# A change to a kernel

A Trainium2 kernel in Tile. Each change is traced through the code before it is run; then its result is given, and at the end why.

## The inputs

From the reference program:

~~~python
D_MODEL = 1024
BATCH = 1
SEQ = 1024
DEPTH = 2
DEC_BATCH = 1
DEC_SEQ = 64
PAST_LEN = 256
CHUNK = 64
N_META = 16
MIX_W = D_MODEL
CONV_W = MIX_W // 4
CONV_K = 3
MLA_HEADS = 8
QK_NOPE = 64
QK_ROPE = 32
V_DIM = 64
MLA_W = MLA_HEADS * V_DIM
Q_LORA = 256
KV_LORA = 128
RWKV_HEAD = 64
RWKV_W = MIX_W - CONV_W - MLA_W
RWKV_HEADS = RWKV_W // RWKV_HEAD
DECAY_LORA = 64
ICLR_LORA = 64
SHIFT_W = 3 * RWKV_W + DECAY_LORA + ICLR_LORA
IN_SPLITS = (CONV_W, CONV_W, CONV_W, CONV_W, Q_LORA, KV_LORA, QK_ROPE, MLA_W, SHIFT_W, RWKV_W)
IN_TOTAL = sum(IN_SPLITS)
IN_OFFSETS = tuple(np.cumsum(IN_SPLITS)[:-1].tolist())
RWKV_OFFSETS = (RWKV_W, 2 * RWKV_W, 3 * RWKV_W, 3 * RWKV_W + DECAY_LORA)
ROPE_BASE = 10000.0
RMS_EPS = 1e-6
GN_EPS = 64e-5
QBLOCK = 128
NEG = -1e30
FAR_CHUNK = 2 ** 30
kernel_name = 'hybrid_conv_mla_rwkv7_stream_step'
~~~

The reference program's inputs, by name, type and shape:

~~~text
x_prompt: float32 [1, 1024, 1024]
x_sample: float32 [1, 64, 1024]
cache_ckv: float32 [2, 1, 256, 128]
cache_krope: float32 [2, 1, 256, 32]
state_conv: float32 [2, 1, 2, 256]
state_shift: float32 [2, 1, 896]
state_wkv: float32 [2, 1, 4, 64, 64]
meta_tokens: float32 [16, 1024]
norm_g: float32 [2, 1024]
w_in: float32 [2, 1024, 3104]
conv_w: float32 [2, 3, 256]
q_norm_g: float32 [2, 256]
w_uq: float32 [2, 256, 768]
kv_norm_g: float32 [2, 128]
w_ukv: float32 [2, 128, 1024]
shift_mu: float32 [2, 896]
decay_w0: float32 [2, 256]
decay_w2: float32 [2, 64, 256]
iclr_a0: float32 [2, 256]
iclr_a2: float32 [2, 64, 256]
key_kk: float32 [2, 256]
key_ka: float32 [2, 256]
bonus_rk: float32 [2, 256]
lnx_w: float32 [2, 256]
lnx_b: float32 [2, 256]
w_out: float32 [2, 1024, 1024]
final_g: float32 [1024]
~~~

## The kernel

This version passes the check below. Parts that the changes do not touch are left out, as marked.

~~~python
from contextlib import ExitStack
import numpy as np
import concourse.bacc as bacc
import concourse.bass as bass
import concourse.tile as tile
from concourse import mybir
from concourse.bass_utils import run_bass_kernel_spmd
F32 = mybir.dt.float32
F32R = mybir.dt.float32r
I32 = mybir.dt.int32
BF16 = mybir.dt.bfloat16
AF = mybir.ActivationFunctionType
ALU = mybir.AluOpType
AX = mybir.AxisListType
DEPTH = 2
# ... lines 16 to 19 left out
DEC = 64
# ... lines 21 to 27 left out
GN = 384
GROUPS = ((0, 336), (336, 384), (720, 384))
# ... lines 30 to 32 left out
BLK = 16
SLOTS = {"x1": (T, 8), "x2": (T, 8), "w": (T, 5), "raw": (1024, 1), "z": (TP, 14), "tp": (TP, 4)}
# ... lines 35 to 61 left out
C_ID, C_BO, C_TRI, C_TRI0, C_X1, C_X2, C_BLK, NCST = 0, 128, 256, 384, 512, 640, 768, 832
# ... lines 63 to 72 left out
class Meter:
# ... lines 74 to 76 left out
        self.seen, self.rings, self.small = {}, {}, False
# ... lines 78 to 105 left out
    def note(self, eng, op, args, kw):
# ... lines 107 to 113 left out
        if eng == "tensor":
# ... lines 115 to 121 left out
            small = l.dtype == F32 and min(size(l), l.shape[0]) == 64
# ... lines 123 to 148 left out
    def last(self, name):
# ... lines 150 to 161 left out
class Net:
    def __init__(self, ctx, tc, nc, I, O, depth):
        self.tc, self.nc, self.I, self.O, self.depth = tc, Meter(nc), I, O, depth
        self.n = 0
        pool = lambda **k: ctx.enter_context(tc.tile_pool(**k))
        self.cp = pool(name="cp", bufs=1)
# ... lines 168 to 172 left out
    def S(self, tag, s, dt=F32):
        w, bufs = SLOTS[tag]
        return self.nc.take(tag, self.sp.tile([128, w], dt, tag=tag, name=self.nm(s), bufs=bufs), bufs)
    def small(self, s, shape, dt=F32, bufs=1, tag=None):
        return self.nc.take(tag or s, self.sp.tile(shape, dt, tag=tag or s, name=self.nm(s), bufs=bufs), bufs)
# ... lines 178 to 247 left out
    def mm(self, out, lhs, rhs, start, stop, group=True):
        self.nc.tensor.matmul(out, lhs, rhs, start=start, stop=stop, skip_group_check=not group)
        self.pump()
    def tr(self, out, src, ident):
        self.nc.tensor.transpose(out, src, ident)
        self.pump()
    def consts(self):
        nc, I = self.nc, self.I
# ... lines 256 to 265 left out
    def c(self, a, n):
        return self.cst[:, a:a + n]
    def params(self, l):
        nc, I = self.nc, self.I
# ... lines 270 to 275 left out
    def lora_weights(self, l):
        nc, I = self.nc, self.I
# ... lines 278 to 285 left out
        nc.scalar.activation(out, ps, AF.Ln, scale=scale, bias=eps)
        nc.scalar.activation(out, out, AF.Exp, scale=-0.5)
    def sigmoid(self, out, src, scale=1.0, nbias=None):
        nc = self.nc
        kw = {} if nbias is None else {"bias": nbias}
        nc.scalar.activation(out, src, AF.Exp, scale=-scale, **kw)
        nc.scalar.activation(out, out, AF.Ln, bias=1.0)
        nc.scalar.activation(out, out, AF.Exp, scale=-1.0)
# ... lines 294 to 297 left out
    def rms_inv(self, tiles, width):
        nc = self.nc
        rs = self.S("tp", "rs")
        for a, n in GROUPS:
            ps = self.psp("ssq")
            q = [self.tmp("sq")[:, :n] for _ in tiles]
# ... lines 304 to 321 left out
        ps = self.psp("ssq")
# ... lines 323 to 331 left out
    def norm(self, out, src, g, b=0, eng=None):
# ... lines 333 to 367 left out
        ps = self.psp("prj")
# ... lines 369 to 380 left out
    def inproj(self, l, h, ms, begin=None, ready=None):
        nc, I, O = self.nc, self.I, self.O
# ... lines 383 to 386 left out
        w, xs = {}, {}
# ... lines 388 to 429 left out
    def inproj_rest(self, l, h):
        nc, I, O = self.nc, self.I, self.O
        gs = list(enumerate(GROUPS))
# ... lines 433 to 443 left out
        rs = self.rms_inv(cq, 256)
        for m in range(2):
            nc.vector.scalar_tensor_tensor(out=cq[m][:, :T], in0=cq[m][:, :T], scalar=self.p(P_QG + m),
                                           in1=rs[:, :T], op0=ALU.mult, op1=ALU.mult)
        self.cq = cq
        rs = self.rms_inv([ckv], 128)
        nc.vector.scalar_tensor_tensor(out=ckv[:, :T], in0=ckv[:, :T], scalar=self.p(P_KVG), in1=rs[:, :T],
                                       op0=ALU.mult, op1=ALU.mult)
# ... lines 452 to 454 left out
        shared, krt = self.S("tp", "kr", F32R), self.S("tp", "krt")
        kr = shared.bitcast(F32)
        for g, (a, n) in gs:
            ps = self.psp("prj")
            for k in range(KT):
                for i in (0, 1) if k == 0 else (1, 0):
                    o, m = ((ps, w[:, k].rearrange("p i c -> p (i c)")), (ps[:64], w[:, k, 0]))[i]
                    self.mm(o[:, :n], m, h[i][k][:, a:a + n], start=k == i == 0, stop=k == KT - 1 and i == 0)
            t, r = krt[:64, a:a + n], kr[:32, a:a + n]
            nc.scalar.activation(t, ps[64:128, :n], AF.Copy)
            nc.vector.tensor_tensor(out=t, in0=ps[:64, :n], in1=t, op=ALU.add)
            self.norm(t, t, g, eng=nc.gpsimd)
            for o, b, e in ((r, 0, 64), (t[0:32], 32, 96)):
                nc.vector.scalar_tensor_tensor(out=o, in0=t[b:b + 32], scalar=1.0 / SCALE,
                                               in1=self.rot[e:e + 32, a:a + n], op0=ALU.mult, op1=ALU.mult)
            nc.vector.tensor_tensor(out=r, in0=r, in1=t[0:32], op=ALU.add)
# ... lines 471 to 473 left out
        nc.sync.dma_start(krc, I["krc"][l])
# ... lines 475 to 478 left out
        for m in range(2):
            xin, u, cv = self.S("tp", "xin"), self.S("tp", "u"), self.S("tp", "cv")
            w = next(self.cols)
            for g, (a, n) in gs:
                nc.scalar.activation(xin[:, a:a + n], self.project(w, h, g)[:, :n], AF.Copy)
# ... lines 484 to 489 left out
            for g, (a, n) in gs:
                ps = self.project(w, h, g)
                for b, e, s in ((a, min(a + n, DEC), 2), (max(a, DEC), a + n, 4)):
                    if e > b:
                        nc.vector.tensor_tensor(out=u[:, b + s:e + s], in0=ps[:, b - a:e - a], in1=xin[:, b:e],
                                                op=ALU.mult)
                yield
            for i, s in enumerate((64, 66 + NMETA + SEQ)):
                nc.sync.dma_start(O["conv"][l, m, i], u[:, s:s + 2])
            for b, e, s in ((0, DEC, 0), (DEC, T, 2)):
                nc.scalar.activation(cv[:, b:e], u[:, b + s:e + s], AF.Copy, scale=self.p(P_CW + 3 * m))
                for j in (1, 2):
                    nc.vector.scalar_tensor_tensor(out=cv[:, b:e], in0=u[:, b + s + j:e + s + j],
                                                   scalar=self.p(P_CW + 3 * m + j), in1=cv[:, b:e],
                                                   op0=ALU.mult, op1=ALU.add)
            for g, (a, n) in gs:
                self.norm(cv[:, a:a + n], cv[:, a:a + n], g, eng=nc.gpsimd)
            w = next(self.cols)
            for g, (a, n) in gs:
                nc.vector.tensor_tensor(out=cv[:, a:a + n], in0=self.project(w, h, g)[:, :n], in1=cv[:, a:a + n],
                                        op=ALU.mult)
                yield
            w = next(self.cols)
            for g, (a, n) in gs:
                t = xin[:, a:a + n]
                self.silu(t, self.project(w, h, g)[:, :n], g)
                nc.vector.tensor_tensor(out=cv[:, a:a + n], in0=cv[:, a:a + n], in1=t, op=ALU.mult)
# ... lines 517 to 519 left out
    def key_tiles(self):
        self.kc = self.S("z", "kc", F32R)[:, :4 * PAST].rearrange("p (j i n) -> p j i n", j=2, i=2)
        self.ka = [[self.S("z", "ka", F32R) for _ in range(2)] for _ in range(2)]
    def value_tiles(self):
        vt = [self.S("x1", "v") for _ in range(2)]
# ... lines 525 to 527 left out
    def attn_shared(self, g):
        nc = self.nc
        for i in range(2):
            for j in range(2):
# ... lines 532 to 536 left out
                nc.scalar.activation(d[64:96], x, AF.Copy)
                nc.vector.tensor_copy(d[96:128], x)
    def attn_load(self, l, pr):
        nc, I = self.nc, self.I
        u = self.small("u", [128, 512], tag=("tri", "lora")[pr % 2])
        w = {"cc": u[:, 0:256], "uk": u[:, 256:384], "uv": u[:, 384:512]}
        nc.sync.dma_start(w["uk"], I["w_uk"][l, :, 128 * pr:128 * (pr + 1)])
        nc.sync.dma_start(w["cc"], I["ckvc"][l])
        nc.sync.dma_start(w["uv"], I["w_uv"][l, :, 128 * pr:128 * (pr + 1)])
        return w
    def attn_load_uq(self, l, pr):
        raw, t = self.S("raw", "uq")[:, 0:512], self.S("w", "uq", F32R)
        self.nc.sync.dma_start(raw, self.I["w_uq"][l, pr])
        self.halves(t[:, 0:512], t[:, 512:1024], raw)
        return t[:, 0:512], t[:, 512:1024]
    def attn_keys(self, w, g):
        a, n = (0, PAST) if g is None else GROUPS[g]
        ps = self.psa("upk", "sc")
        self.mm(ps[:, :n], w["uk"], w["cc"] if g is None else self.ckv[:, a:a + n], start=True, stop=True)
# ... lines 556 to 558 left out
    def attn_values(self, w, b, m):
        cc, ckv = w["cc"], self.ckv
        src = [cc[:, 0:128], cc[:, 128:256], ckv[:, 0:PAD0], ckv[:, DEC:PAD0]]
        src += [ckv[:, PAD0 + 128 * j:PAD0 + 128 * (j + 1)] for j in range(8)]
        ps = self.psa("val", "sc")
        n = src[b].shape[1]
        for i in range(m):
            self.mm(ps[:n, 128 * i:128 * (i + 1)], src[b + i], w["uv"], start=True, stop=True)
        self.evict(self.vs(b, m)[:n], ps[:n, :128 * m])
    def evict(self, out, ps):
        nc = self.nc
        if nc.free["scalar"] < nc.free["vector"] + LEAN:
            nc.scalar.activation(out, ps, AF.Copy)
        else:
            nc.vector.tensor_copy(out, ps)
    def cq_tiles(self):
        self.cqs = [self.S("x1", "cqhi", F32R) for _ in range(2)], [self.S("z", "cqlo", F32R) for _ in range(2)]
# ... lines 576 to 579 left out
    def queries(self, w, q0, n):
        nc, (wh, wl), (ch, cl) = self.nc, w["uq"], self.cqs
        if n > 256:
            hi, lo = (self.S("w", "qa", F32R)[:, :2 * n].rearrange("p (j n) -> p j n", j=2) for _ in range(2))
            v = [self.psa("upq", "sc")[:, :n].unsqueeze(1) for _ in range(2)]
        else:
            hi, lo = self.S("w", "qa", F32R)[:, :1024].rearrange("p (i j n) -> i p j n", i=2, j=2)
            ps = self.psa("upq", "sc").rearrange("p (j n) -> p j n", j=2)
            v = [ps[:, j:j + 1] for j in range(2)]
        for j in range(2):
            for k in range(2):
                c, t = slice(128 * (2 * k + j), 128 * (2 * k + j + 1)), slice(q0, q0 + n)
                for i, (a, b) in enumerate(((wh, ch), (wh, cl), (wl, ch))):
                    self.mm(v[j][:, 0, :], a[:, c], b[k][:, t], start=k == i == 0, stop=k == 1 and i == 2)
        for d, h, x in [(ps, hi, lo)] if n <= 256 else [(v[j], hi[:, j:j + 1], lo[:, j:j + 1]) for j in range(2)]:
            j = d.shape[1]
            t = self.tmp("qt")[:, :j * n].rearrange("p (j n) -> p j n", j=j)
            nc.vector.tensor_tensor(out=t, in0=d, in1=self.rot[:, q0:q0 + n].unsqueeze(1).to_broadcast([128, j, n]), op=ALU.mult)
            nc.scalar.activation(h, t, AF.Copy)
            nc.gpsimd.tensor_tensor(out=x, in0=t, in1=h.bitcast(F32), op=ALU.subtract)
        return hi, lo
    def score(self, ps, q, k, start, stop):
        for i, (a, b) in enumerate(((q[0], k[0]), (q[0], k[1]), (q[1], k[0]))):
            self.mm(ps, a, b, start=start and i == 0, stop=stop and i == 2)
    def attention(self, l):
# ... lines 605 to 608 left out
        at = {x: n for n, x in enumerate(steps)}
        qa, keyed, valued, pt, turned, gates = {}, set(), set(), {}, [], {}
        count = {"scored": 0, "begun": 0, "p": 0, "out": 0, "jobs": 0}
        reached = lambda what, x: (lambda: count[what] >= x)
        def prepare():
# ... lines 614 to 616 left out
            for pr in range(4):
# ... lines 618 to 627 left out
                for g in (None, 0, 1, 2):
                    if pr == 0:
                        self.attn_shared(g)
                    yield reached("scored", at[pr, -1, 0]), w["uk"], w["cc"], "sc"
                    self.attn_keys(w, g)
                    keyed.add((pr, g))
# ... lines 634 to 641 left out
                for x in ((0, 2), (2, 1), (3, 1), (4, 4), (8, 4)):
                    yield reached("out", 5 * pr), w["uv"], "sc"
                    self.attn_values(w, *x)
                    valued.add((pr, x[0]))
                self.valued = pr == 3
                for u in (1, 2, 3):
                    yield (reached("begun", at[pr, u - 1, 0]),)
# ... lines 649 to 651 left out
                if pr < 3:
                    yield (reached("begun", at[pr, 3, 0]),)
                    w = self.attn_load(l, pr + 1)
                    w["uq"] = self.attn_load_uq(l, pr + 1)
        def scores():
            for pr, u, j in steps:
# ... lines 658 to 662 left out
                st = self.small("st", [128, 16], bufs=4)
                out = []
                for i in blocks:
# ... lines 666 to 676 left out
                    for c, (b, e) in enumerate(zip(cuts, cuts[1:])):
                        tag = "sc" if e - b > NMETA else "tr"
# ... lines 679 to 683 left out
                        if u < 0:
                            self.mm(ps[:m, :n], self.hide[:, :m], self.hide[:, 192:192 + n], start=True, stop=False)
                            self.score(ps[:m, 0:PAST], q, [self.kc[:, j, x, :] for x in range(2)], False, False)
                            self.score(ps[:m, PAST:n], q, [x[:, 0:PAD0] for x in ka], False, True)
                        else:
                            last = c == npc - 1
                            self.score(ps[:, :e - b], q, [x[:, DEC + b:DEC + e] for x in ka], True, not last)
                            if last:
                                self.mm(ps[:, e - b - 64:e - b], self.hide[:, 0:128], self.hide[:, 128:192], start=False, stop=True)
                        nc.vector.tensor_reduce(out=nm[:, c:c + 1], in_=ps[:m, :e - b], op=ALU.max, axis=AX.X, negate=True)
# ... lines 694 to 696 left out
                    else:
                        nc.vector.tensor_reduce(out=mi, in_=nm, op=ALU.min, axis=AX.X)
                    p = self.S("x2", "p")[:m]
                    for c, (b, e, ps) in enumerate(pcs):
                        nc.scalar.activation(p[:, b:e], ps[:m, :e - b], AF.Exp, bias=mi, accum_out=sm[:, c:c + 1])
                    if npc > 1:
                        nc.vector.tensor_reduce(out=den, in_=sm[:, :npc], op=ALU.add, axis=AX.X)
                    nc.vector.reciprocal(den, den)
                    if nc.free["gpsimd"] + 1.2e-3 * n + POOL < nc.free["vector"]:
                        nc.gpsimd.tensor_tensor(out=p[:, :n], in0=p[:, :n], in1=den.to_broadcast([m, n]), op=ALU.mult)
                    else:
                        nc.vector.tensor_scalar(p[:, :n], p[:, :n], den, None, op0=ALU.mult)
# ... lines 709 to 719 left out
        def transpose():
            for pr, u in units:
                yield (reached("scored", at[pr, u, 1] + 1),)
                ps2 = [pt[pr, u, j] for j in range(2)]
                q0, n = span(u)
                gates[pr, u] = self.small("gt", [128, 256], bufs=2)
                nc.sync.dma_start(gates[pr, u][:, :n], self.gd[2 + pr, :, q0:q0 + n])
                for js in jobs(u):
                    key = lambda b: (0, 128, PAST)[b] if u < 0 else 0 if b == 3 else NMETA + 128 * (b - 4)
                    yield lambda: len(turned) - count["jobs"] < JOBS, *ps2[0], *ps2[1], "tr"
                    ps = self.psa("tr", "tr")
                    for b, k, c, m, o, _, _ in js:
                        for j, p in enumerate(ps2):
                            for i, x in enumerate(p):
                                if o <= 128 * i:
                                    w, d = x.shape[0], c + j * m + 128 * i - o
                                    self.tr(ps[:k, d:d + w], x[:, key(b):key(b) + k], self.c(C_ID, w)[:w])
                    k, e = js[0][1], max(x[2] + 2 * x[3] for x in js)
                    t = self.small("pt", [128, 512], bufs=JOBS)[:k, :e]
                    self.evict(t, ps[:k, :e])
                    turned.append(t)
                count["p"] -= len(ps2[0]) + len(ps2[1])
        def outputs():
            for pr, u in units:
                todo, po = jobs(u), None
                while todo:
                    size = -(-len(todo) // -(-len(todo) // BATCH))
                    batch, todo = todo[:size], todo[size:]
                    blocks = [b for js in batch for b, *_ in js]
                    yield (lambda: len(turned) >= count["jobs"] + size and all((pr, 4 * (b // 4) if b > 3 else 0 if b < 2 else b) in valued for b in blocks),)
                    ts = turned[count["jobs"]:count["jobs"] + size]
                    yield *ts, *(self.v[b][:k] for js in batch for b, k, *_ in js), *(() if po else ("po",))
                    po = po or self.ps("po", "po")
                    for t, js in zip(ts, batch):
                        for b, k, c, m, o, start, stop in js:
                            for j in range(2):
                                r = slice(64 * j, 64 * j + 64)
                                self.mm(po[r, o:o + m], self.v[b][:k, r], t[:, c + j * m:c + (j + 1) * m], start=start, stop=stop)
                    count["jobs"] += size
                q0, n = span(u)
                yo = self.small("yo", [128, 256], bufs=2)
                nc.vector.tensor_tensor(out=yo[:, :n], in0=po[:, :n], in1=gates[pr, u][:, :n], op=ALU.mult)
                nc.sync.dma_start(self.yd[4 + pr, :, q0:q0 + n], yo[:, :n])
                count["out"] += 1
# ... lines 764 to 770 stand in the diff
                if i:
                    yield (lambda: i - 1 in begun,)
                yield (lambda: {6, p[1], 2 + p[1], 4 + p[1]} <= self.have,)
                yield from self.rwkv_prep(l, i, *p)
                made[i] = self.made
            self.prepped = True
        def scan():
            for i, p in enumerate(parts):
                yield (lambda: i in made,)
                begun.add(i)
                yield from self.rwkv_scan(l, i, *p, *made[i])
                done[i] = self.scanned
        def finish():
            for i, p in enumerate(parts):
# ... lines 785 to 790 stand in the diff
        nc, I, O = self.nc, self.I, self.O
        tag = self.rwkv_tag(i)
        S = lambda s: self.S(tag, s)
        gc = slice(GN * g, GN * (g + 1))
        lora = self.small("lora", [128, 512])[:, :GN]
        nc.sync.dma_start(lora, self.zd[6, :, gc])
        wl = lora[0:64]
        self.sigmoid(wl, wl, 2.0)
        nc.vector.tensor_scalar(wl, wl, 2.0, -1.0, op0=ALU.mult, op1=ALU.add)
        wr = S("wr")
        r, k, v = (wr[:, GN * x:GN * (x + 1)] for x in range(3))
        for x, m in ((k, 2), (r, 0), (v, 4)):
            nc.sync.dma_start(x, self.zd[m + hp, :, gc])
# ... lines 804 to 821 stand in the diff
                    start=True, stop=True)
        nc.vector.tensor_tensor(out=bb.rearrange("p (t f) -> p t f", f=128),
                                in0=ps[:, :GN].rearrange("p (t f) -> p t f", f=128),
                                in1=self.w0b[:, hc].unsqueeze(1).to_broadcast([128, 3, 128]), op=ALU.add)
        self.sigmoid(bb, bb)
        ps = rp("icl")
# ... lines 828 to 835 stand in the diff
        nc.vector.tensor_scalar(rn, ps[:, :GN], 1e-24, None, op0=ALU.max)
        nc.scalar.activation(rn, rn, AF.Ln)
        nc.scalar.activation(rn, rn, AF.Exp, scale=-0.5)
        nc.vector.scalar_tensor_tensor(out=kk, in0=k, scalar=self.p(P_KK + hp), in1=rn, op0=ALU.mult, op1=ALU.mult)
        yield bb, "rw"
        ps = rp("cum")
        for t in range(3):
            tri = self.c(C_TRI0 if g == 0 and t == 0 else C_TRI, 128)
            self.mm(ps[:, 128 * t:128 * (t + 1)], bb[:, 128 * t:128 * (t + 1)], tri, start=True, stop=True)
        nc.scalar.activation(e1, ps[:, :GN], AF.Exp)
# ... lines 846 to 890 stand in the diff
        scr = nc.dram_tensor(f"tri{l}_{g}_{hp}", (3, 6, 8, BLK, BLK), F32).ap()
        nc.sync.dma_start(scr[0].rearrange("t b r k -> (b r) t k"), dg)
# ... lines 893 to 909 stand in the diff
            nc.vector.tensor_tensor(out=tm[:, :n, n + 1:], in0=up[:, :n, n:n + 1].to_broadcast(o), in1=up[:, n:n + 1, n + 1:].to_broadcast(o),
                            op=ALU.mult)
            nc.vector.tensor_tensor(out=up[:, :n, n + 1:], in0=up[:, :n, n + 1:], in1=tm[:, :n, n + 1:], op=ALU.add)
        nc.gpsimd.memset(tri[:, 0].rearrange("p r k -> p (r k)")[:, 0:BLK * BLK:BLK + 1], 1.0)
# ... lines 914 to 920 stand in the diff
        for y, d in ((1, dq), (2, dt)):
# ... lines 922 to 928 stand in the diff
            o = ps[:, :GN].rearrange("p (t n) -> p t n", n=64)
            for t in range(6):
                for c in range(2):
                    self.mm(o[cr(c), t, :], lhs[cr(c), t, :], rhs[cr(c), t, :], start=True, stop=True)
            return o
        mk = lambda i: self.lev[:, i].unsqueeze(1).to_broadcast([128, 6, 64])
        o = prod(A, Tm)
        nc.scalar.activation(Pm, o, AF.Copy)
        yield Pm, "rw"
        oq, ot = prod(Pm, Q), prod(Q, Pm)
        nc.vector.copy_predicated(Q, mk(0), oq)
        nc.vector.copy_predicated(Tm, mk(1), ot)
        yield Q, Tm, "rw"
        lo, hi = slice(0, 32), slice(32, 64)
        rows = lambda c, x: slice(64 * c + x.start, 64 * c + x.stop)
        def block(dst, r, cc, lhs, lc, rhs, k):
            ps = rp("inv")
            o = ps[:, :GN].rearrange("p (t n) -> p t n", n=64)
            for t in range(6):
                for c in range(2):
                    self.mm(o[rows(c, r), t, cc], lhs[rows(c, k), t, lc], rhs[rows(c, k), t, cc], start=True, stop=True)
            nc.scalar.activation(dst[rows(0, r), :, cc], o[rows(0, r), :, cc], AF.Copy)
            nc.vector.tensor_copy(dst[rows(1, r), :, cc], o[rows(1, r), :, cc])
# ... lines 952 to 1012 stand in the diff
                    nc.vector.tensor_scalar(dst[b, b], ps[b, b], dc[b, ci:ci + 1], None, op0=ALU.mult)
                else:
                    nc.vector.scalar_tensor_tensor(out=dst[b, b], in0=ps[b, b], scalar=dc[b, ci:ci + 1], in1=sd[b, b],
                                                   op0=ALU.mult, op1=ALU.add)
# ... lines 1017 to 1048 stand in the diff
        nc.vector.tensor_tensor(out=v6(y), in0=v6(y), in1=b6(1), op=ALU.mult)
        yield y, "rs"
        ps = self.ps("ym", "rs")
        for t in range(3):
            self.tr(ps[:, 128 * t:128 * (t + 1)], y[:, 128 * t:128 * (t + 1)], self.c(C_ID, 128))
        y = fm
        yield (ps,)
        nc.scalar.activation(y, ps[:, :GN], AF.Identity, scale=self.p(P_LW + hp), bias=self.p(P_LB + hp))
        nc.gpsimd.tensor_tensor(out=y, in0=y, in1=bon, op=ALU.add)
        gate = sq
        a, n = GROUPS[g]
        for b, e, s in (((0, PAD0, 0), (PAD0, n, PAD1 - PAD0)) if g == 0 else ((0, n, 0),)):
            nc.sync.dma_start(gate[:, b + s:e + s], self.gd[hp, :, a + b:a + e])
            nc.gpsimd.tensor_tensor(out=y[:, b + s:e + s], in0=y[:, b + s:e + s], in1=gate[:, b + s:e + s], op=ALU.mult)
            nc.sync.dma_start(self.yd[2 + hp, :, a + b:a + e], y[:, b + s:e + s])
    def mix(self, main, side, streams, fill):
        self.solo = self.prepped = self.projected = self.valued = self.queried = self.halved = False
        self.scored = self.steps = self.spent = 0
        streams = [[(), q] for q in streams]
        early = streams[ORDER.index("prepare")]
# ... lines 1069 to 1075 left out
    def half_weight(self, l, m, i):
        raw, t = self.S("raw", "wraw")[:, 0:512], self.S("w", "wo", F32R)
        hi, lo = t[:, 0:512], t[:, 512:1024]
        self.nc.sync.dma_start(raw, self.I["w_out"][l, m, :, 512 * i:512 * (i + 1)])
        self.halves(hi, lo, raw)
        return hi, lo
    def outproj_first(self, l, xres):
# ... lines 1083 to 1086 left out
        for k, (s, t) in enumerate((("tp", "tp"), ("tp", "tp"), ("x1", "x1"), ("x1", "x1"))):
            hi.append(self.S(s, "yhi", F32R))
            lo.append(self.S(t, "ylo", F32R))
            raw = self.S("z", "yraw")[:, :T]
# ... lines 1091 to 1094 left out
        def load(m):
            if m:
                ws[m] = self.half_weight(l, m, 0)
            self.xn.append(self.S("z", "xn"))
            nc.sync.dma_start(self.xn[m][:, :T], xres[m])
        slot = lambda m: m < 4 or m < 6 and self.halved or m == 6 and self.valued or self.queried
        for m in range(KT):
# ... lines 1102 to 1107 left out
            for a, n in GROUPS:
                yield wl, hi[0][:, a:a + n], lo[0][:, a:a + n], "fill", lambda: m < HOLD or self.scored >= HELD
                ps = self.psa("prj", "fill") if self.racing else self.psp("prj")
                for k in range(4):
                    c = slice(128 * k, 128 * (k + 1))
                    for i, (w, x) in enumerate(((wh, hi), (wh, lo), (wl, hi))):
                        if k or i:
                            yield hi[k][:, a:a + n], lo[k][:, a:a + n]
                        self.mm(ps[:, :n], w[:, c], x[k][:, a:a + n], start=k == i == 0, stop=k == 3 and i == 2)
                x = self.xn[m][:, a:a + n]
                nc.vector.tensor_tensor(out=x, in0=ps[:, :n], in1=x, op=ALU.add)
    def outproj(self, l, h):
        nc, xn = self.nc, self.xn
        hi, lo = [self.S("z", "yhi", F32R) for _ in range(4)], [self.S("tp" if k else "z", "ylo", F32R) for k in range(4)]
# ... lines 1122 to 1127 left out
        acc = self.S("z", "acc")
        ws = {}
        def part(m, g, a, n):
            ps = self.psp("prj")
            wh, wl = ws[m]
            for k in range(4):
                c = slice(128 * k, 128 * (k + 1))
                for i, (w, x) in enumerate(((wh, hi), (wh, lo), (wl, hi))):
                    self.mm(ps[:, :n], w[:, c], x[k][:, a:a + n], start=k == i == 0, stop=k == 3 and i == 2)
            x = xn[m][:, a:a + n]
            nc.vector.tensor_tensor(out=x, in0=ps[:, :n], in1=x, op=ALU.add)
# ... lines 1139 to 1141 left out
            if not h and m in SHARED:
                nc.scalar.activation(x, x, AF.Copy, scale=self.p(P_FG + m))
# ... lines 1144 to 1161 left out
    def output(self, x, acc, a, n):
        nc, per = self.nc, min(4, T // n)
        r = acc[:, a:a + n]
        for b in range(0, KT, per):
            ks = range(b, min(b + per, KT))
            out = self.S(("x1", "x2")[b // per % 2], "out")[:, :len(ks) * n].rearrange("p (k n) -> p k n", n=n)
            for k in ks:
                c, o = x[k][:, a:a + n], out[:, k - b, :]
                if k in SHARED:
                    nc.gpsimd.tensor_tensor(out=o, in0=c, in1=r, op=ALU.mult)
                else:
                    nc.vector.scalar_tensor_tensor(out=o, in0=c, scalar=self.p(P_FG + k), in1=r, op0=ALU.mult, op1=ALU.mult)
            nc.sync.dma_start(self.O["y"][b:b + len(ks), :, a:a + n].rearrange("k p n -> p k n"), out)
    def run(self):
        nc, I, O, tc = self.nc, self.I, self.O, self.tc
        nc.scalar.preload_act_table_set("natural_log_exp_and_others")
        x = [self.S("z", "x") for _ in range(KT)]
        acc = self.S("z", "acc")
        self.ones = self.cp.tile([128, 128], F32, name="ones")
        nc.vector.memset(self.ones, 1.0)
        self.eps = self.cp.tile([128, 2], F32, name="eps")
        nc.vector.memset(self.eps[:, 0:1], RMS_EPS)
        nc.vector.memset(self.eps[:, 1:2], GN_EPS)
        def load(g):
            a, n = GROUPS[g]
            for k in range(KT):
                nc.sync.dma_start(x[k][:, a:a + n], I["x"][k, :, a:a + n])
        self.params(0)
        self.cols = self.columns(0)
        next(self.cols)
        load(0)
# ... lines 1193 to 1198 stand in the diff
        h = parts()
        for l in range(self.depth):
            self.yd = nc.dram_tensor(f"yd{l}", (KT, 128, T), F32).ap()
            self.gd = nc.dram_tensor(f"gd{l}", (6, 128, T), F32).ap()
            self.zd = nc.dram_tensor(f"zd{l}", (7, 128, TP), F32).ap()
            self.rs = self.S("w", "rs")
            def begin(g):
                if l == 0:
                    for k in range(KT):
                        self.scaled(h, x[k], k, g)
                    for k in range(KT):
                        self.sumsq(acc, x[k], k, GROUPS[g])
            self.have = set()
            self.inproj(l, h, MIXED[:EARLY], begin, lambda g: self.inv(self.rs, acc, GROUPS[g]))
            self.mix(self.inproj_rest(l, h), self.rwkv(l), self.attention(l), self.outproj_first(l, xres))
            last = l == self.depth - 1
            if not last:
                self.params(l + 1)
                self.lora_weights(l + 1)
                h = parts()
            x, acc = self.outproj(l, None if last else h)
            if not last:
# ... lines 1221 to 1225 left out
def build(tc, nc, I, O, depth=DEPTH):
    with ExitStack() as ctx:
        Net(ctx, tc, nc, I, O, depth).run()
def constants():
# ... lines 1230 to 1247 left out
    cst[:, C_ID:C_ID + 128] = np.eye(128)
    same = (i[:, None] // 64) == (i[None, :] // 64)
# ... lines 1250 to 1254 left out
    up, upi = f[:, None] < n[None, :], f[:, None] <= n[None, :]
    blk = (f[:, None] // BLK) == (n[None, :] // BLK)
    cst[:, C_X1:C_X1 + 64] = up & blk
    cst[:, C_X1 + 64:C_X1 + 128] = upi
    cst[:, C_X2:C_X2 + 64] = up
    cst[:, C_X2 + 64:C_X2 + 128] = upi
    cst[:, C_BLK:C_BLK + 64] = blk
    lev = np.zeros((128, 2, 64), np.int32)
    rb, cb = f[:, None] // BLK, n[None, :] // BLK
# ... lines 1264 to 1266 left out
def pack(a):
    g = {k: np.asarray(v) for k, v in a.items()}
    L = DEPTH
    x = np.concatenate([g["x_sample"][0], g["meta_tokens"], g["x_prompt"][0]], 0)
    cw, ql, kvl, rw = 256, 256, 128, 256
# ... lines 1272 to 1277 left out
    def tiles(w, starts, n=128):
# ... lines 1279 to 1283 left out
    swap = np.concatenate([np.arange(16, 32), np.arange(0, 16)])
    wkr = w_in[:, :, kr:kr + 32]
    wkr = np.concatenate([wkr, wkr[:, :, swap]], 2)
    uq = g["w_uq"].reshape(L, 256, HEADS, NOPE + ROPE)
    rope = uq[..., NOPE:]
    uq = np.concatenate([uq, rope[..., swap]], 3).reshape(L, 2, 128, 4, 2, 128)
# ... lines 1290 to 1292 left out
    fm = lambda v: v.reshape(L, -1, 128).transpose(0, 2, 1)
# ... lines 1294 to 1296 left out
    par = np.concatenate([fm(g["norm_g"]), fm(g["q_norm_g"]), fm(g["kv_norm_g"]), fm(g["shift_mu"]),
                          fm(g["state_shift"][:, 0]), fm(g["iclr_a0"]), fm(g["key_kk"]), fm(g["key_ka"]),
                          fm(g["bonus_rk"]), fm(g["lnx_w"]), fm(g["lnx_b"]), cwt, cst, fg], 2)
    zero = np.zeros_like(g["decay_w2"])
    out = {
# ... lines 1302 to 1307 left out
        "wkv": g["state_wkv"][:, 0].transpose(0, 1, 3, 2).reshape(L, 2, 128, 64),
# ... lines 1309 to 1311 left out
OUTS = {"y": (KT, 128, T), "ckv": (DEPTH, 128, T), "kr": (DEPTH, ROPE, T), "conv": (DEPTH, 2, 2, 128, 2),
        "shift": (DEPTH, 128, 7, 2), "wkv": (DEPTH, 2, 2, 128, 64)}
def unpack(r):
# ... lines 1315 to 1319 left out
    wkv = r["wkv"].reshape(DEPTH, 2, 4, 64, 64).transpose(0, 1, 2, 4, 3)
    return tuple(cc(o) for o in (
        y[PAD0:][None], y[:DEC][None],
        ckv[:, :, DEC:], kr[:, :, DEC:], conv[:, 1][:, None], shift[:, 0][:, None], wkv[:, 0][:, None],
        ckv[:, :, :DEC], kr[:, :, :DEC], conv[:, 0][:, None], shift[:, 1][:, None], wkv[:, 1][:, None]))
def kernel(**inputs):
    arrays = pack(inputs)
    nc = bacc.Bacc("TRN2", target_bir_lowering=False, num_devices=1, dynamic_dma_scratch_size=1024)
    I = {k: nc.dram_tensor(k, v.shape, mybir.dt.from_np(v.dtype), kind="ExternalInput").ap() for k, v in arrays.items()}
    O = {k: nc.dram_tensor("o_" + k, s, F32, kind="ExternalOutput").ap() for k, s in OUTS.items()}
    with tile.TileContext(nc) as tc:
        build(tc, nc, I, O)
    r = run_bass_kernel_spmd(nc, [arrays], core_ids=[0])
    return unpack({k: np.asarray(r.results[0]["o_" + k]) for k in OUTS})
~~~

## The check

Each version is built for the chip and then run in the instruction-level simulator with its race detector on. The run must end, and the outputs must be finite and agree with the reference within bounds. A version can fail by a data race, a semaphore race, a deadlock, NaN or inf, wrong values, a read of memory that it has not written, or a refusal by the build. The simulator fills memory that was never written with NaN and refuses most reads of bytes that still belong to an earlier tile. Tile gives a tile its slot at its first write; tiles of one tag take their slots in the order in which the code first writes them, while other ready work may be reordered; a deadlock over slots is found when the kernel is built.

## Change 1, to the kernel above

~~~diff
--- before.py
+++ after.py
@@ -764,7 +764,6 @@
         return [locals()[x]() for x in ORDER]
     def rwkv(self, l):
         parts = [(g, hp) for hp in range(2) for g in range(3)]
-        self.state = [None, None]
         made, begun, done = {}, set(), {}
         def prep():
             for i, p in enumerate(parts):
@@ -785,6 +784,9 @@
                 yield (lambda: i in done and ("gate", p[1]) in self.have,)
                 yield from self.rwkv_finish(l, *p, *done[i])
         return [finish(), scan(), prep()]
+    def state_tile(self):
+        self.turns_of_state += 1
+        return self.states[self.turns_of_state % len(self.states)]
     def rwkv_tag(self, i):
         return "z"
     def rwkv_prep(self, l, i, g, hp):
@@ -804,18 +806,22 @@
         yield lora, k, "rw"
         rp = lambda s: self.ps(s, "rw")
         hc = slice(128 * hp, 128 * hp + 128)
-        wa, wb = S("wa"), S("wb")
-        e1, e2, a = (wa[:, GN * x:GN * (x + 1)] for x in range(3))
-        ar = wb[:, 0:2 * GN].rearrange("p (i t) -> p i t", i=2)
-        kk, rn, bb = wb[:, 0:GN], wb[:, GN:2 * GN], wb[:, 2 * GN:3 * GN]
+        wa, wq, wx = S("wa"), S("wq"), S("wx")
+        third = lambda w, x: w[:, GN * x:GN * (x + 1)]
+        e1, e2, a = (third(wa, x) for x in range(3))
+        kk, rn, bb = third(wq, 0), third(wq, 1), third(wx, 2)
         ch = lambda x: x.rearrange("p (c t) -> p c t", t=64)
-        wt = S("wt")
-        tm = [wt[:, GN * i:GN * (i + 1)] for i in range(3)]
-        def turned(d, src):
+        pair = lambda x: x.rearrange("p (t c n) -> p t c n", c=2, n=64)
+        cs = lambda t, c: slice(128 * t + 64 * c, 128 * t + 64 * c + 64)
+        cr = lambda c: slice(64 * c, 64 * c + 64)
+        def turned(src):
             ps = rp("tm")
             for t in range(3):
-                self.tr(ps[:, 128 * t:128 * (t + 1)], src[:, 128 * t:128 * (t + 1)], self.c(C_ID, 128))
-            nc.scalar.activation(d, ps[:, :GN], AF.Copy)
+                self.tr(ps[:, 128 * t:128 * (t + 1)], src(t), self.c(C_ID, 128))
+            return ps[:, :GN].rearrange("p (t f) -> p t f", f=128)
+        def spread(dst, ps, swap):
+            for x in range(2):
+                self.evict(dst[cr(x)].rearrange("p (t c f) -> p t c f", t=3, c=2)[:, :, 1 - x if swap else x, :], ps[cr(x)])
         ps = rp("ldp")
         for t in range(3):
             self.mm(ps[:, 128 * t:128 * (t + 1)], lora[:, 128 * t:128 * (t + 1)], self.w2[:, hc],
@@ -828,8 +834,6 @@
         self.mm(ps[:, :GN], self.w2[:, 256 + 128 * hp:384 + 128 * hp], lora, start=True, stop=True)
         nc.scalar.activation(kk, k, AF.Square, scale=self.p(P_KK + hp))
         self.sigmoid(a, ps[:, :GN], nbias=self.na0[:, hp:hp + 1])
-        yield bb, "rw"
-        turned(tm[0], v)
         yield kk, "rw"
         ps = rp("kkn")
         self.mm(ps[:, :GN], self.c(C_BO, 128), kk, start=True, stop=True)
@@ -846,45 +850,49 @@
         nc.scalar.activation(e2, ps[:, :GN], AF.Exp, scale=-1.0)
         dc = self.small("dc", [128, 6], bufs=2)
         nc.gpsimd.tensor_copy(dc, ch(e1)[:, :, 63])
+        wb, wt = S("wb"), S("wt")
+        ar = wb.rearrange("p (t s n) -> p t s n", t=3, n=64)
+        kb, at = wt[:, 0:768], third(wt, 2).rearrange("p (t f) -> p t f", t=3)
+        kb6 = kb.rearrange("p (c f) -> p c f", f=128)
         yield a, kk, e2
-        nc.vector.tensor_tensor(out=bb, in0=kk, in1=a, op=ALU.mult)
-        nc.vector.tensor_tensor(out=bb, in0=bb, in1=e2, op=ALU.mult)
-        nc.vector.scalar_tensor_tensor(out=ch(kk)[:, :, 1:64], in0=ch(kk)[:, :, 1:64], scalar=-1.0, in1=ch(e1)[:, :, 0:63],
-                                       op0=ALU.mult, op1=ALU.mult)
-        nc.vector.tensor_scalar(ch(kk)[:, :, 0:1], ch(kk)[:, :, 0:1], -1.0, None, op0=ALU.mult)
-        nc.gpsimd.tensor_tensor(out=rn, in0=r, in1=e1, op=ALU.mult)
+        nc.vector.tensor_tensor(out=rn, in0=kk, in1=a, op=ALU.mult)
+        for c in range(2):
+            nc.vector.tensor_tensor(out=pair(bb)[:, :, 1 - c, :], in0=pair(rn)[:, :, c, :], in1=pair(e2)[:, :, c, :], op=ALU.mult)
+            nc.vector.scalar_tensor_tensor(out=ar[:, :, 1 - c, 1:64], in0=pair(kk)[:, :, c, 1:64], scalar=-1.0, in1=pair(e1)[:, :, c, 0:63],
+                                           op0=ALU.mult, op1=ALU.mult)
+            nc.vector.tensor_scalar(ar[:, :, 1 - c, 0:1], pair(kk)[:, :, c, 0:1], -1.0, None, op0=ALU.mult)
+        nc.gpsimd.tensor_tensor(out=ar[:, :, 2:6:3, :], in0=pair(r), in1=pair(e1), op=ALU.mult)
         nc.vector.tensor_scalar(a, a, self.p(P_KA + hp), self.oka[:, hp:hp + 1], op0=ALU.mult, op1=ALU.add)
         nc.gpsimd.tensor_tensor(out=k, in0=k, in1=a, op=ALU.mult)
         nc.vector.scalar_tensor_tensor(out=r, in0=r, scalar=self.p(P_RK + hp), in1=k, op0=ALU.mult, op1=ALU.mult)
         kt = a
         nc.vector.tensor_tensor(out=kt, in0=k, in1=e2, op=ALU.mult)
         yield bb, "rw"
-        turned(tm[1], bb)
+        spread(kb, turned(lambda t: bb[:, 128 * t:128 * (t + 1)]), True)
         yield kt, "rw"
-        turned(tm[2], kt)
-        vT, bT, kT = (d.rearrange("p (t f) -> p t f", t=3) for d in tm)
-        yield tm[2], rn, "rw"
-        wq, wx, wi = S("wq"), S("wx"), wa
+        spread(kb, turned(lambda t: kt[:, 128 * t:128 * (t + 1)]), False)
+        yield ar[:, :, 2:6:3, :], "rw"
+        wi = wa
         v4 = lambda x, n: x.rearrange("p (j t n) -> p j t n", j=2, n=n)
         X1, X2 = v4(wq[:, 0:768], 128), v4(wx[:, 0:768], 128)
         AV = v4(wq[:, 768:1152], 64)
-        A, Tm, Pm = (v4(wi[:, GN * i:GN * (i + 1)], 64) for i in range(3))
+        A, Tm, Pm = (v4(third(wi, i), 64) for i in range(3))
         quad = [(t, c) for t in range(3) for c in range(2)]
-        cs = lambda t, c: slice(128 * t + 64 * c, 128 * t + 64 * c + 64)
-        cr = lambda c: slice(64 * c, 64 * c + 64)
         msk = lambda x, n: self.c(x, n).unsqueeze(1).to_broadcast([128, 3, n])
-        def chunks(X, lhs, m):
+        arc = lambda t, c, j: ar[cr(j), t, 0:6:5, :] if c else ar[cr(j), t, 1:3, :]
+        def chunks(X, lhs, m, swap):
             pj = [rp("x0"), rp("x1")]
             for t, c in quad:
+                x = 1 - c if swap else c
                 for j in range(2):
-                    self.mm(pj[j][cr(c), 128 * t:128 * (t + 1)].rearrange("p (i n) -> p i n", i=2), lhs[cr(j), cs(t, c)],
-                                     ar[cr(j), :, cs(t, c)], start=True, stop=True)
+                    self.mm(pj[j][cr(x), 128 * t:128 * (t + 1)].rearrange("p (i n) -> p i n", i=2), lhs[cr(j), cs(t, x)],
+                            arc(t, c, j), start=True, stop=True)
             for j in range(2):
                 p3 = pj[j][:, :GN].rearrange("p (t n) -> p t n", t=3)
                 nc.vector.tensor_tensor(out=X[:, j], in0=p3, in1=msk(m, 128), op=ALU.mult)
                 if X is X1:
                     nc.scalar.activation(A[:, j], p3[:, :, 0:64], AF.Copy)
-        chunks(X1, bb, C_X1)
+        chunks(X1, bb, C_X1, True)
         dg = self.small("dg", [128, 6, BLK])
         nc.vector.tensor_reduce(out=dg, in_=wq[:, 0:768].rearrange("p (t n) -> p t n", n=128)[:, :, 0:64].rearrange("p t (b k) -> p t k b", k=BLK),
                                 op=ALU.add, axis=AX.X)
@@ -893,17 +901,27 @@
         tri = self.small("tri", [128, 512])[:48].rearrange("p (i r k) -> p i r k", i=2, k=BLK)
         nc.sync.dma_start(tri[:, 0], scr[0].rearrange("t b r k -> (t b) r k"))
         yield X1, "rw"
-        chunks(X2, kt, C_X2)
+        chunks(X2, kt, C_X2, False)
         yield r, "rw"
         ps = rp("bon")
         self.mm(ps[:, :GN], self.c(C_BO, 128), r, start=True, stop=True)
         nc.vector.tensor_tensor(out=bb, in0=ps[:, :GN], in1=v, op=ALU.mult)
+        uv = wr[:, 0:768]
+        uv6 = uv.rearrange("p (c f) -> p c f", f=128)
+        yield v, "rw"
+        spread(uv, turned(lambda t: v[:, 128 * t:128 * (t + 1)]), False)
+        yield ar, "rw"
+        nc.scalar.activation(at, turned(lambda t: wb[:, GN * t:GN * t + 128]), AF.Copy)
+        yield X2, uv, "rw"
         jtc = [(j, t, c) for j in range(2) for t in range(3) for c in range(2)]
-        ps = rp("av")
-        o = ps[:, :GN].rearrange("p (j t n) -> p j t n", j=2, n=64)
+        ps = [rp("av"), rp("yv")]
+        o = [x[:, :GN].rearrange("p (j t n) -> p j t n", j=2, n=64) for x in ps]
         for j, t, c in jtc:
-            self.mm(o[cr(c), j, t, :], X2[cr(c), j, t, 0:64], vT[cr(c), t, cr(j)], start=True, stop=True)
-        nc.scalar.activation(AV, o, AF.Copy)
+            for i in range(2):
+                self.mm(o[i][cr(c if i else 1 - c), j, t, :], X2[cr(c), j, t, 64 * i:64 * i + 64], uv6[cr(c), 2 * t + c, cr(j)],
+                        start=True, stop=True)
+        nc.scalar.activation(AV, o[0], AF.Copy)
+        nc.scalar.activation(X2[:, :, :, 64:128], o[1], AF.Copy)
         up, tm = tri[:, 0], tri[:, 1]
         for n in range(1, BLK - 1):
             o = [48, n, BLK - 1 - n]
@@ -914,7 +932,7 @@
         nc.vector.tensor_copy(tm, up.rearrange("p r k -> p k r"))
         nc.sync.dma_start(scr[1:3].rearrange("x t b r k -> (t b) x r k"), tri)
         dq, dt = dg, self.small("dt", [128, 6, BLK])
-        spread = lambda x: x.unsqueeze(2).to_broadcast([128, 6, 4, BLK])
+        wide = lambda x: x.unsqueeze(2).to_broadcast([128, 6, 4, BLK])
         blk = self.c(C_BLK, 64).rearrange("p (b k) -> p b k", k=BLK).unsqueeze(1).to_broadcast([128, 6, 4, BLK])
         Q = wq[:, 0:768].rearrange("p (t n) -> p t n", n=128)[:, :, 0:64]
         A, Tm, Pm = (x.rearrange("p j t n -> p (j t) n") for x in (A, Tm, Pm))
@@ -922,7 +940,7 @@
             nc.sync.dma_start(d, scr[y].rearrange("t b r k -> (b r) t k"))
         yield dq, dt
         for y, d, o in ((1, dq, Q), (2, dt, Tm)):
-            nc.vector.tensor_tensor(out=o.rearrange("p t (b k) -> p t b k", k=BLK), in0=spread(d), in1=blk, op=ALU.mult)
+            nc.vector.tensor_tensor(out=o.rearrange("p t (b k) -> p t b k", k=BLK), in0=wide(d), in1=blk, op=ALU.mult)
         yield Q, Tm, "rw"
         def prod(lhs, rhs):
             ps = rp("inv")
@@ -952,61 +970,55 @@
         block(Pm, hi, lo, A, hi, Tm, lo)
         yield Pm, "rw"
         block(Q, lo, hi, Pm, lo, Q, hi)
-        yield (Q,)
-        self.made = dc, wb, wt, wq, wx
-    def rwkv_scan(self, l, i, g, hp, dc, wb, wt, wq, wx):
+        yield Q, AV, at, "rw"
+        ps = [rp("w"), rp("qav")]
+        o = ps[1][:, :GN].rearrange("p (j t n) -> p j t n", j=2, n=64)
+        for t, c in quad:
+            for j in range(2):
+                b = cr(1 - c)
+                self.mm(ps[0][cr(j), cs(t, c)], at[b, t, cr(j)], X1[b, j, t, 0:64], start=True, stop=True)
+        for j, t, c in jtc:
+            b = cr(1 - c)
+            self.mm(o[b, j, t, :], X1[b, j, t, 0:64], AV[b, j, t, :], start=True, stop=True)
+        nc.scalar.activation(ar[:, :, 3:5, :], pair(ps[0][:, :GN]), AF.Copy)
+        nc.vector.tensor_copy(AV, o)
+        yield ar, AV
+        self.made = dc, wb, kb6, uv6, wq, wx
+    def rwkv_scan(self, l, i, g, hp, dc, wb, kb, uv, wq, wx):
         nc, I, O = self.nc, self.I, self.O
-        state = self.state
         rp = lambda s: self.ps(s, "rs")
-        ar = wb[:, 0:2 * GN].rearrange("p (i t) -> p i t", i=2)
-        vT, bT, kT = (wt[:, GN * i:GN * (i + 1)].rearrange("p (t f) -> p t f", t=3) for i in range(3))
         v4 = lambda x, n: x.rearrange("p (j t n) -> p j t n", j=2, n=n)
-        X1, X2 = v4(wq[:, 0:768], 128), v4(wx[:, 0:768], 128)
-        Q = X1[:, :, :, 0:64]
-        AV, UU = v4(wq[:, 768:1152], 64), wx[:, 768:1152].rearrange("p (t f) -> p t f", t=3)
+        X1, X2, QAV = v4(wq[:, 0:768], 128), v4(wx[:, 0:768], 128), v4(wq[:, 768:1152], 64)
         quad = [(t, c) for t in range(3) for c in range(2)]
-        cs = lambda t, c: slice(128 * t + 64 * c, 128 * t + 64 * c + 64)
         cr = lambda c: slice(64 * c, 64 * c + 64)
-        ss = self.S(self.rwkv_tag(i), "ss")[:, 0:768].rearrange("p (c n) -> p c n", n=128)
-        nc.gpsimd.memset(ss, 0.0)
+        two = lambda x: x.rearrange("p (j n) -> p j n", j=2)
+        if g == 0:
+            nc.gpsimd.memset(X2[cr(1), :, 0, 0:64], 0.0)
         for t, c in quad:
             ci = 2 * t + c
             sample, meta = g == 0 and ci == 0, g == 0 and ci == 1
+            b = cr(1 - c)
             if sample:
+                s = self.state_tile()
                 for j in range(2):
-                    nc.sync.dma_start(ss[cr(j), 0, cr(j)], I["wkv"][l, hp, cr(j), :])
-            elif ci == 0:
-                nc.vector.tensor_copy(ss[:, 0, :], state[hp])
-            if not meta:
+                    nc.sync.dma_start(s[cr(j), cr(j)], I["wkv"][l, hp, cr(j), :])
+            elif not meta:
+                s = self.state
+            if meta:
+                nc.vector.tensor_copy(two(uv[b, ci, :]), QAV[b, :, t, :])
+            else:
+                yield s, "rs"
                 sd = self.small("sd", [128, 128])
-                nc.scalar.activation(sd, ss[:, ci, :], AF.Copy, scale=dc[:, ci:ci + 1])
-            xs = self.small("xs", [128, 128])
-            avc = AV[cr(c), :, t, :]
-            x3 = xs[cr(c), :].rearrange("p (j n) -> p j n", j=2)
-            if meta:
-                nc.vector.tensor_copy(x3, avc)
-            else:
+                nc.scalar.activation(sd, s, AF.Copy, scale=dc[:, ci:ci + 1])
                 ps = rp("xp")
-                self.mm(ps[:, 0:128], ar[:, 0, 128 * t:128 * (t + 1)], ss[:, ci, :], start=True, stop=True)
-                nc.vector.tensor_tensor(out=x3, in0=ps[cr(c), 0:128].rearrange("p (j n) -> p j n", j=2), in1=avc, op=ALU.add)
-            yield x3, "rs"
-            ps = rp("up")
-            for j in range(2):
-                self.mm(ps[cr(c), cr(j)], Q[cr(c), j, t, :], xs[cr(c), cr(j)], start=True, stop=True)
-            nc.vector.tensor_copy(UU[cr(c), t, :], ps[cr(c), 0:128])
-            yield UU[cr(c), t, :], "rs"
+                self.mm(ps[:, 0:128], wb[:, GN * t + 128 + 128 * c:GN * t + 256 + 128 * c], s, start=True, stop=True)
+                nc.vector.tensor_tensor(out=two(uv[b, ci, :]), in0=two(ps[b, 0:128]), in1=QAV[b, :, t, :], op=ALU.add)
+                nc.scalar.activation(X2[cr(c), :, t, 0:64], two(ps[cr(c), 0:128]), AF.Copy)
+            yield uv[b, ci, :], "rs"
             ps = rp("sp")
-            for x, y, z in ((kT, vT, True), (bT, UU, False)):
-                for j in range(2):
-                    self.mm(ps[cr(j), cr(j)], x[cr(c), t, cr(j)], y[cr(c), t, cr(j)], start=z, stop=not z)
+            self.mm(ps[:, 0:128], kb[:, ci, :], uv[:, ci, :], start=True, stop=True)
             last = g == 2 and ci == 5
-            if sample or last:
-                dst = self.small("so", [128, 128], bufs=3)
-            elif ci == 5:
-                dst = self.small("so", [128, 128], bufs=3)
-                nc.gpsimd.memset(dst, 0.0)
-            else:
-                dst = ss[:, ci + 1, :]
+            dst = self.state_tile()
             for j in range(2):
                 b = cr(j)
                 if meta:
@@ -1017,32 +1029,29 @@
             if sample or last:
                 for j in range(2):
                     nc.sync.dma_start(O["wkv"][l, 1 if sample else 0, hp, cr(j), :], dst[cr(j), cr(j)])
-            elif ci == 5:
-                state[hp] = dst
-            yield dst, "rs"
+            self.state = dst
+        nc.gpsimd.tensor_tensor(out=X2[:, :, :, 0:64], in0=X2[:, :, :, 0:64], in1=X2[:, :, :, 64:128], op=ALU.add)
+        yield uv, "rs"
         ps = rp("yp")
-        o = lambda t, c: ps[cr(c), 128 * t:128 * (t + 1)]
-        seen = set()
-        for t, c in quad:
-            if g or 2 * t + c != 1:
-                self.mm(o(t, c), ar[:, 1, cs(t, c)], ss[:, 2 * t + c, :], start=c not in seen, stop=False, group=False)
-                seen.add(c)
         for t in range(3):
             for j in range(2):
-                for i, (X, V) in enumerate(((X2, vT), (X1, UU))):
-                    for c in range(2):
-                        self.mm(o(t, c)[:, cr(j)], X[cr(c), j, t, 64:128], V[cr(c), t, cr(j)], start=False,
-                                stop=t == 2 and j == i == 1, group=False)
-        self.scanned = ps, wb, wx
-    def rwkv_finish(self, l, g, hp, ps, wb, wy):
-        nc, bon = self.nc, wb[:, 2 * GN:3 * GN]
-        y, sq, fm = wy[:, 0:GN], wy[:, GN:2 * GN], wy[:, 2 * GN:3 * GN]
+                for c in range(2):
+                    b = cr(1 - c)
+                    self.mm(ps[cr(c), 128 * t + 64 * j:128 * t + 64 * j + 64], X1[b, j, t, 64:128], uv[b, 2 * t + c, cr(j)],
+                            start=True, stop=True)
+        self.scanned = ps, wq, wx
+    def rwkv_finish(self, l, g, hp, ps, wq, wx):
+        nc, bon = self.nc, wx[:, 2 * GN:3 * GN]
+        y, sq, fm = wq[:, 0:GN], wq[:, GN:2 * GN], wq[:, 2 * GN:3 * GN]
         gs = self.small("gs", [128, 2, 6], bufs=2)
         v6 = lambda x: x.rearrange("p (c n) -> p c n", n=64)
         b6 = lambda i: gs[:, i, :].unsqueeze(2).to_broadcast([128, 6, 64])
-        nc.vector.tensor_reduce(out=gs[:, 0, :], in_=v6(ps[:, :GN]), op=ALU.add, axis=AX.X)
+        tj = lambda x: x.rearrange("p (t j n) -> p t j n", j=2, n=64)
+        y0 = wx[:, 0:768].rearrange("p (j t n) -> p t j n", j=2, n=128)[:, :, :, 0:64]
+        nc.vector.tensor_tensor(out=tj(y), in0=tj(ps[:, :GN]), in1=y0, op=ALU.add)
+        nc.vector.tensor_reduce(out=gs[:, 0, :], in_=v6(y), op=ALU.add, axis=AX.X)
         nc.vector.tensor_scalar(gs[:, 0, :], gs[:, 0, :], 1.0 / 64, None, op0=ALU.mult)
-        nc.vector.tensor_tensor(out=v6(y), in0=v6(ps[:, :GN]), in1=b6(0), op=ALU.subtract)
+        nc.vector.tensor_tensor(out=v6(y), in0=v6(y), in1=b6(0), op=ALU.subtract)
         nc.scalar.activation(sq, y, AF.Square)
         nc.vector.tensor_reduce(out=gs[:, 1, :], in_=v6(sq), op=ALU.add, axis=AX.X)
         self.rsqrt(gs[:, 1, :], gs[:, 1, :], 1.0 / 64, self.eps[:, 1:2])
@@ -1193,6 +1202,9 @@
         load(1)
         load(2)
         self.consts()
+        self.states, self.turns_of_state = [self.cp.tile([128, 128], F32, name=f"state{i}") for i in range(4)], 0
+        for z in self.states:
+            nc.gpsimd.memset(z, 0.0)
         self.lora_weights(0)
         xres = I["x"]
         parts = lambda: ([self.S("x1", "hhi", F32R) for _ in range(KT)], [self.S("x2", "hlo", F32R) for _ in range(KT)])
~~~

### Trace

1. Hunks in order.
 - `rwkv`: drops the per-`hp` list `self.state`. Adds `state_tile`, which rotates over four resident tiles.
 - `rwkv_prep`, opening: "z" tiles are now `wa, wq, wx`, later `wb, wt`. `kk, rn` move to `wq`, `bb` to `wx` columns 768:1152. `turned` returns PSUM; `spread` evicts halves.
 - Middle: `ar` becomes six 64-column slots per t; `kb` stacks b and k; `at` holds transposed a. `chunks` gains `swap`.
 - After `chunks(X2…)`: `uv` in `wr`, plus banks `av` and `yv`. Rename `wide`.
 - End of prep: new banks `w`, `qav`, written back to `ar` slots 3:5 and `AV`.
 - `rwkv_scan`: drops `ss`, `xs`, `up`; one merged `xp`, one merged `sp`.
 - `rwkv_finish`: y is the `yp` bank plus `y0` in `wx`.
 - `run`: four zeroed [128,128] tiles in `cp`.

2. State tiles. Is one `self.state` enough for both `hp`? `parts` runs g 0,1,2 for hp 0, then for hp 1. Each hp starts with the sample chunk, which takes a fresh tile, then the meta chunk, which reads none and sets `dst`. The chain restarts there, so nothing crosses. The tiles are written only at `dst[b, b]` and the DMA blocks, so the off-diagonal zeros of the memset persist. Turns at g=0: sample s=1, dst=2, meta dst=3, ci=2 reads 3 and writes 0. Source and destination differ each time; the reuse four turns later is a WAR that Tile tracks. The distinct names keep the four apart, and the four take 2 KiB per partition.

3. `ar` coverage. `ar[:, :, 1 - c, …]` fills s=1 for c=0 and s=0 for c=1. `ar[:, :, 2:6:3, :]` fills s=2 and 5. Slots 3 and 4 are filled from `pair(ps[0][:, :GN])`. `arc` for c=0 takes 1:3, giving (a0, r0); for c=1 `0:6:5` takes 0 and 5, giving (a1, r1). The transpose source `wb[:, GN * t:GN * t + 128]` is slots 0,1, so rows 0:64 of `at` are a of c=1 and rows 64:128 are a of c=0. That matches `b = cr(1 - c)`. All bytes are written before `yield ar, AV` hands over.

4. `kb` and `uv`. `bb` is stored swapped, so its transpose has c=1 in rows 0:64. With swap, x=0 goes to chunk slot 1 and x=1 to slot 0. Therefore `kb6[:, ci]` has k in `cr(c)` and b in `cr(1-c)`. `uv6` has v in `cr(c)` from `spread(…, False)` and u in `cr(1-c)` from the scan. The `sp` product sums both over 128 rows, and only its diagonal blocks are read. No unwritten half remains: for meta, `two(uv[b, ci, :])` is copied from `QAV`.

5. Overwrites. `uv = wr[:, 0:768]` covers r and k; r is last read by `bon` before it, k before that; v sits at 768. `X1` covers kk, rn, whose readers come earlier. `bb` becomes the bonus after `chunks(X1…)` and the spread. In `wx`, columns 64:128 of X2 are replaced after both av and yv matmuls read them; Tile orders that.

6. Scan algebra. `wb[:, GN*t + 128 + 128*c …]` gives slots (2,3) for c=0, so rows 0:64 are r·S and rows 64:128 are u; for c=1 slots (4,5), reversed. `uv[b]` and `X2[cr(c)]` take the right halves. For meta at t=0, c=1 the y term is memset to 0 at `X2[cr(1), :, 0, 0:64]`. Algebra agrees with u = Qᵀ(aᵀS + AV).

7. Slots of "z": six per part against seven before. The scan now takes none, so the scan cannot block on a slot behind the next prep. A new slot cycle is not visible in the printed lines.

8. PSUM writes by row tile. Several matmuls here contract over 64 rows, so each occupies one row half of the array. PSUM tile by tile: which row halves reach which output quadrants?
 - `chunks`: rows `cr(j)`, bank `pj[j]`. One row half per bank.
 - `av`: rows `cr(c)`, output `cr(1 - c)`; `yv`: rows `cr(c)`, output `cr(c)`. One row half per quadrant pair.
 - `qav`: rows b, output b. One.
 - new `yp`: rows `cr(1-c)`, output `cr(c)`. One.
 - `w`: `self.mm(ps[0][cr(j), cs(t, c)], at[b, t, cr(j)], X1[b, j, t, 0:64], …)` with `b = cr(1 - c)`.

9. The `w` loop by hand. First trip t=0, c=0: rows 64:128; j=0 writes partitions 0:64, columns 0:64; j=1 writes partitions 64:128. Second trip t=0, c=1: rows 0:64; j=0 writes partitions 0:64, columns 64:128, of the same 2 KiB bank. Middle, t=1: rows 64:128 again, columns 128:192, then rows 0:64, columns 192:256. Last, t=2, c=1: rows 0:64, columns 320:384. So both row halves write one bank and the same quadrants, in adjacent instructions.

10. Does anything order them? The Trainium skill's PSUM page says different row tiles may not access one bank at the same time, that software must synchronise this, and that such writes in one bank × quadrant raise the collision error. Its TensorE page says matmuls on distinct row groups run concurrently, starting a few ns apart. Both instructions sit on the TensorE queue, and Tile gives two TensorE instructions queue order only, which its own description excludes as sufficient across row tiles. No semaphore stands between c=0 and c=1 of a t; `pump`, called in `mm`, is not printed, but nothing waits on the previous matmul. The columns differ, but the conflict goes by bank and quadrant. This one stays open.

11. The removed code never did this: its `sp` had one row half per c, and its `yp` matched row half `cr(c)` to output `cr(c)`.

12. Weighing. Layout, masks, lifetimes and state rotation close. The `w` bank is written by both row halves into the same quadrants on every part, in program order with no wait, so it is met in the first prep. If the detector follows row-tile conflicts within a bank, the run should stop there as a PSUM conflict. The remaining chance of a pass is that those back-to-back matmuls are not taken to overlap.

Verdict before the run: it fails with a data race (chance of passing: 23 in 100).

### Result

The version failed with a data race.

~~~text
PsumBankConflict: PSUM bank conflict (core 0): PE WRITE(w_164_1343) and the earlier PE WRITE(w_164_1343) both use PSUM bank 5, partitions 0-31, and nothing orders them: the earlier instruction is PE instruction #724 and engine PE is only synchronized with PE instructions through #710. PSUM collision: two Tensor Engine matmuls from different row tiles (stationary operands at SBUF partitions 64 and 0, tiling mode 64x64) write the same PSUM bank quadrant (partitions 0-63 and 0-63) without ordering. The PE array runs different row tiles of one tiling mode concurrently; on trn2 this is NRT error 1004 (PSUM_COLLISION) at 4 or more fp32 columns per matmul and silently wrong sums at 1-2 columns.
Prior Instruction I-1345 :  PE Matmult wait:S[DVE_49]>=192 out=[dt.float32@w_164_1343_set:[[512, 64], [1, 64]]] in=[dt.float32@wq_111_821_set+73728:[[1152, 64], [1, 64]], dt.float32@wt_119_865_set+74496:[[1152, 64], [1, 64]]] start_tensor_calc=True stop_tensor_calc=True tile_size=(64, 64) tile_position=(64, 0) 
Current Instruction I-1347 :  PE Matmult out=[dt.float32@w_164_1343_set+64:[[512, 64], [1, 64]]] in=[dt.float32@wq_111_821_set:[[1152, 64], [1, 64]], dt.float32@wt_119_865_set+768:[[1152, 64], [1, 64]]] start_tensor_calc=True stop_tensor_calc=True tile_size=(64, 64) tile_position=(0, 0) 
~~~

## Trying a fix

Steps 8 to 10 found it: I-1345 reads rows 64:128 and I-1347 rows 0:64, the `c` = 0 and `c` = 1 trips at t = 0, `j` = 0. Both write `w_164_1343` in bank 5, partitions 0-63, 64 columns apart. Each row half needs its own PSUM tile.

~~~diff
--- before.py
+++ after.py
@@ -972,14 +972,16 @@
         block(Q, lo, hi, Pm, lo, Q, hi)
         yield Q, AV, at, "rw"
-        ps = [rp("w"), rp("qav")]
-        o = ps[1][:, :GN].rearrange("p (j t n) -> p j t n", j=2, n=64)
+        ps = [rp("w0"), rp("w1")]
         for t, c in quad:
             for j in range(2):
                 b = cr(1 - c)
-                self.mm(ps[0][cr(j), cs(t, c)], at[b, t, cr(j)], X1[b, j, t, 0:64], start=True, stop=True)
+                self.mm(ps[c][cr(j), 64 * t:64 * t + 64], at[b, t, cr(j)], X1[b, j, t, 0:64], start=True, stop=True)
+        for c in range(2):
+            nc.scalar.activation(ar[:, :, 3 + c, :], ps[c][:, 0:192].rearrange("p (t n) -> p t n", n=64), AF.Copy)
+        ps = rp("qav")
+        o = ps[:, :GN].rearrange("p (j t n) -> p j t n", j=2, n=64)
         for j, t, c in jtc:
             b = cr(1 - c)
             self.mm(o[b, j, t, :], X1[b, j, t, 0:64], AV[b, j, t, :], start=True, stop=True)
-        nc.scalar.activation(ar[:, :, 3:5, :], pair(ps[0][:, :GN]), AF.Copy)
         nc.vector.tensor_copy(AV, o)
         yield ar, AV
~~~

Tile `w0` is written only from rows 64:128 and `w1` only from rows 0:64, so no bank of this product meets both row halves; each goes to its own `ar` slot, 3 or 4. The new risk is a third PSUM tile per part, softened by evicting both before `qav` is first written, so two slots suffice there. The code that never ran, scan and finish, agrees by hand but may still hide a fault. Chance of passing: 77 in 100.

The patched version passed the check.

The run confirms the cure in the simulator's check; the patched version was not run on a chip. `w0` and `w1` each meet one row half, and nothing of the change is undone. The cost is a third PSUM tile, two evictions for one, and `qav` may have to wait for a slot. The split and the earlier evictions were tried together, so the run does not show that moving the evictions was needed. The printed half-height products show no other place to mend.

## Why change 1 failed

The rule is the Trainium skill's, from its PSUM page: two row tiles may not write one bank × quadrant at the same time, and software must order them. Tile gives two TensorE instructions queue order only, which does not do that.

Before the change this product did not exist: `xp` contracted all 128 partitions, and `up` matched row half to output half. A chip would be harmed, since these writes have 64 fp32 columns and the page measured error 1004 from 4 up.

The trace in hindsight. The trace's verdict was right, and by the right cause. Steps 9 and 10 decided it: they name the `w` bank, the two row halves and the missing wait.

Step 5 is false in "after both av and yv matmuls read them": with `64 * i:64 * i + 64`, `av` reads X2 columns 0:64 and only `yv` reads 64:128.

Step 9 is false in "the same quadrants, in adjacent instructions": the j=1 matmul of c=0 stands between the same-quadrant writes.

The result settles step 12's remaining doubt: the detector does flag row tiles on different columns of one bank. The patched version's pass bears out the layout and scan algebra of steps 3, 4 and 6, and shows no slot cycle of the kind step 7 left to unprinted lines.

To carry over. When matmuls that contract over fewer than 128 rows are regrouped into one PSUM tile, list for each bank and 32-partition quadrant the row tiles that write it; two different row tiles of one tiling mode need separate PSUM tiles, different quadrants, or a wait or an explicit drain, since queue order and disjoint columns do not suffice.
